# A change to a kernel

A Trainium2 kernel in Tile. Each change is traced through the code before it is run; then its result is given, and at the end why.

## The inputs

From the reference program:

~~~python
D_MODEL = 1024
BATCH = 1
SEQ = 512
DEPTH = 2
GRID_W = 64
D_GROUP = 256
N_GROUPS = 4
D_MIX = N_GROUPS * D_GROUP
HEAD_DIM = 64
CONV_A_WIDTH = 31
CONV_B_WIDTH = 3
SWA_Q_HEADS = D_GROUP // HEAD_DIM
SWA_KV_HEADS = 2
SWA_WINDOW = 128
SWA_BLOCK = 128
NA_HEADS = D_GROUP // HEAD_DIM
NA_KH_MAX = 8
NA_KW = 16
ROPE_THETA = 10000.0
EPS = 1e-6
NEG_INF = -1e30
SPLIT_SIZES = (
    D_GROUP, D_GROUP, D_GROUP,
    D_GROUP, D_GROUP, D_GROUP, D_GROUP,
    SWA_Q_HEADS * HEAD_DIM, SWA_KV_HEADS * HEAD_DIM,
    SWA_KV_HEADS * HEAD_DIM, D_GROUP,
    NA_HEADS * HEAD_DIM, NA_HEADS * HEAD_DIM,
    NA_HEADS * HEAD_DIM, D_GROUP,
)
D_IN = sum(SPLIT_SIZES)
POOL_GROUPS = 4
POOL_GROUP_DIM = D_MODEL // 16
POOL_WIDTH = POOL_GROUPS * POOL_GROUP_DIM
POOL_WINDOWS = (2, 4, 8, 16)
MLA_HEADS = 8
MLA_NOPE_DIM = D_MODEL // 16
MLA_ROPE_DIM = D_MODEL // 32
MLA_V_DIM = D_MODEL // 16
MLA_Q_RANK = 3 * D_MODEL // 8
MLA_KV_RANK = D_MODEL // 4
Q_BLOCK = 128
LRU_HEADS = 4
def setup_inputs(seed=0):
    out = dict(first_inputs(seed))
    for name, value in second_inputs(seed + 1).items():
        if name != "x":
            out[name + "_2"] = value
    return out
def setup_inputs(seed=0):
    import zlib
    import numpy as np
    out = dict(_drawn_inputs(seed))
    spreads = {}
    factors = {'conv_a_b': 4.096,
     'ln_a_g': 3.239,
     'ln_a_b': 8.0,
     'swa_sink': 8.0,
     'na_rpb': 8.0,
     'g_q_2': 8.0,
     'g_kv_2': 6.788,
     'b_lru_a_2': 48.336,
     'b_lru_x_2': 23.309,
     'b_gate_2': 8.0}
    for name, (base, spread) in spreads.items():
        noise = np.random.default_rng([zlib.crc32(name.encode()), seed]).standard_normal(out[name].shape)
        drawn = base * np.exp(spread * noise) if base else spread * noise
        out[name] = __import__('jax').numpy.asarray(drawn.astype(out[name].dtype))
    for name, factor in factors.items():
        out[name] = (out[name] * factor).astype(out[name].dtype)
    return out
~~~

## The kernel

This version passes the check below. Parts that the changes do not touch are left out, as marked.

~~~python
from contextlib import ExitStack
import numpy as np
import concourse.bass as bass
import concourse.tile as tile
from concourse import mybir
from concourse._compat import with_exitstack
F32 = mybir.dt.float32
F32R = mybir.dt.float32r
I32 = mybir.dt.int32
AF = mybir.ActivationFunctionType
ALU = mybir.AluOpType
PSUM = bass.MemoryType.PSUM
P = 128
S = 512
D = 1024
KD = D // P
DEPTH = 2
EPS = 1e-6
NEG = -1e30
FLOOR = -3.0e38
CH = 1024
WORK = 8
PROBS = 2
RAW, WBUF = 2, 3
FIRST = (14, 15)
AU, AV, AZ, BB, BC, BX, BZ, CQ, CK, CV, CZ, DQ, DK, DV, DZ = 0, 2, 4, 6, 8, 10, 12, 14, 16, 17, 18, 20, 22, 24, 26
SWA_ORDER = (0, 2, 1, 3)
_VECS = [
    ("norm_g", DEPTH, D), ("conv_a_b", DEPTH, 256), ("ln_a_g", DEPTH, 256), ("ln_a_b", DEPTH, 256),
    ("final_norm_g", 1, D), ("g_mix_2", DEPTH, D), ("pool_scale_2", DEPTH, 256), ("g_q_2", DEPTH, 384),
    ("g_kv_2", DEPTH, 256), ("conv_b_2", DEPTH, 256), ("b_lru_a_2", DEPTH, 256), ("b_lru_x_2", DEPTH, 256),
    ("lru_lambda_2", DEPTH, 256), ("b_gate_2", DEPTH, 3072), ("g_ffn_2", DEPTH, D),
]
_CONVS = [("conv_a_w", DEPTH, 31), ("conv_b_w", DEPTH, 3), ("conv_w_2", DEPTH, 4)]
HEADED = ("w_pool_grp_2", "w_lru_a_2", "w_lru_x_2")
VCOL = {}
_n = 0
for _name, _l, _w in _VECS:
    VCOL[_name] = (_n, _w // P)
    _n += _l * _w // P
for _name, _l, _w in _CONVS:
    VCOL[_name] = (_n, 2 * _w)
    _n += _l * 2 * _w
NVEC = _n
@with_exitstack
def two_blocks(ctx: ExitStack, tc: tile.TileContext, g: dict):
    nc = tc.nc
    V, A, G, T = nc.vector, nc.scalar, nc.gpsimd, nc.tensor
    cst = ctx.enter_context(tc.tile_pool(name="cst", bufs=1))
    wp = ctx.enter_context(tc.tile_pool(name="wp", bufs=1))
    ap_ = ctx.enter_context(tc.tile_pool(name="act", bufs=1))
    ps = ctx.enter_context(tc.tile_pool(name="ps", bufs=1, space=PSUM))
    cnt = [0]
    def uniq(n):
        cnt[0] += 1
        return f"{n}_{cnt[0]}"
    def work(n="w", shape=(P, S), dt=F32):
        return ap_.tile(list(shape), dt, tag="work", name=uniq(n), bufs=WORK)
    def gate(n="g", shape=(P, S), dt=F32):
        return ap_.tile(list(shape), dt, tag="gate", name=uniq(n), bufs=16)
    def hl(n="hl", dt=F32R):
        return ap_.tile([P, S], dt, tag="hl", name=uniq(n), bufs=32)
    def small(n="s", dt=F32):
        return ap_.tile([P, 8], dt, tag="small", name=uniq(n), bufs=24)
    def mmps(n="mm"):
        return ps.tile([P, S], F32, tag="mm", name=uniq(n), bufs=3)
    def auxps(n="aux"):
        return ps.tile([P, S], F32, tag="t", name=uniq(n), bufs=2)
    def scps(n="sc"):
        return ps.tile([P, S], F32, tag="sc", name=uniq(n), bufs=2)
    def tps(n="t"):
        return ps.tile([P, S], F32, tag="t", name=uniq(n), bufs=2)
    def ops(n="o"):
        return ps.tile([P, S], F32, tag="o", name=uniq(n), bufs=1)
    x = [ap_.tile([P, S], F32, tag=f"x{k}", name=f"x{k}", bufs=1) for k in range(KD)]
    vec = cst.tile([P, NVEC], F32, name="vec")
    nc.sync.dma_start(out=vec, in_=g["vec"])
    nc.sync.dma_start(out=x[0], in_=g["xT"][0:P, :])
    def col(name, l, c):
        o, w = VCOL[name]
        o += l * w + c
        return vec[:, o : o + 1]
    def const(name, shape):
        t = cst.tile(list(shape), F32, name="c_" + name)
        nc.sync.dma_start(out=t, in_=g[name])
        return t
    ones = cst.tile([P, 1], F32, name="ones")
    G.memset(ones, 1.0)
    ones_r = cst.tile([P, P], F32R, name="ones_r")
    A.activation(ones_r, ones.to_broadcast([P, P]), AF.Copy)
    def split(src, hi, lo, scale=None, n=None):
        if scale is None:
            A.activation(hi, src, AF.Copy)
            V.tensor_tensor(lo, src, hi.bitcast(F32), op=ALU.subtract)
        else:
            A.activation(hi, src, AF.Copy, scale=scale)
            V.scalar_tensor_tensor(lo, src, scale, hi.bitcast(F32), op0=ALU.mult, op1=ALU.subtract)
    def split_tile(src, scale=None, n="h"):
        hi, lo = hl(n + "h"), hl(n + "l")
        split(src, hi, lo, scale)
        return hi, lo
    def weights(dram, kk, m):
        n = kk * m
        raw = wp.tile([P, CH], F32, tag="raw", name=uniq("raw"), bufs=RAW)
        nc.sync.dma_start(out=raw[:, :n], in_=dram)
        hi = wp.tile([P, CH], F32R, tag="whi", name=uniq("whi"), bufs=WBUF)
        lo = wp.tile([P, CH], F32R, tag="wlo", name=uniq("wlo"), bufs=WBUF)
        split(raw[:, :n], hi[:, :n], lo[:, :n])
        h = hi[:, :n].rearrange("p (k m) -> p k m", k=kk)
        l = lo[:, :n].rearrange("p (k m) -> p k m", k=kk)
        return h, l
    def mm3(out, terms, first=True, last=True):
        n = len(terms)
        for i, ((wh, wl), (xh, xl)) in enumerate(terms):
            T.matmul(out, lhsT=wh, rhs=xh, start=(first and i == 0), stop=False)
            T.matmul(out, lhsT=wh, rhs=xl, start=False, stop=False)
            T.matmul(out, lhsT=wl, rhs=xh, start=False, stop=(last and i == n - 1))
    def gemm(dram, xs, order=None):
        kk = len(xs)
        h, l = weights(dram, kk, P)
        out = mmps()
        mm3(out, [((h[:, k, :], l[:, k, :]), xs[k]) for k in order or range(kk)])
        return out
    def ahead(drams, xs, banks):
        outs = [bank() for bank in banks]
        ws = [weights(d, KD, P) for d in drams[:2]]
        for ks in (range(KD - 1), range(KD - 1, KD)):
            for out, (h, lo) in zip(outs, ws):
                for k in ks:
                    mm3(out, [((h[:, k, :], lo[:, k, :]), xs[k])], k == 0, k == KD - 1)
        h, lo = weights(drams[2], KD, P)
        mm3(outs[2], [((h[:, k, :], lo[:, k, :]), xs[k]) for k in range(KD)])
        return outs
    def token_sums(parts):
        p = auxps("ss")
        for b in range(4):
            for i, t in enumerate(parts):
                T.matmul(p[:, b : b + 1], lhsT=t[:, b * P : (b + 1) * P], rhs=ones,
                         start=(i == 0), stop=(i == len(parts) - 1))
        return p[:, :4]
    def mean_eps(ss, n):
        v = small("v")[:, : ss.shape[1]]
        V.tensor_scalar(v, ss, 1.0 / n, EPS, op0=ALU.mult, op1=ALU.add)
        return v
    def rsqrt(v):
        y, t = small("y")[:, : v.shape[1]], small("t")[:, : v.shape[1]]
        V.tensor_scalar(y.bitcast(I32), v.bitcast(I32), 1, None, op0=ALU.arith_shift_right)
        V.tensor_scalar(y.bitcast(I32), y.bitcast(I32), -1.0, float(0x5F3759DF), op0=ALU.mult, op1=ALU.add)
        for _ in range(3):
            V.tensor_tensor(t, y, y, op=ALU.mult)
            V.scalar_tensor_tensor(t, t, -0.5, v, op0=ALU.mult, op1=ALU.mult)
            V.scalar_tensor_tensor(y, t, 1.5, y, op0=ALU.add, op1=ALU.mult)
        return y
    def spread(y, n="rstd"):
        yh, yl = small("yh", dt=F32R)[:, :4], small("yl", dt=F32R)[:, :4]
        V.tensor_copy(yh, y)
        V.tensor_tensor(yl, y, yh.bitcast(F32), op=ALU.subtract)
        p = auxps("sp")
        dh, dl = work("dh", dt=F32R), work("dl", dt=F32R)
        for b in range(4):
            V.tensor_scalar(dh[:, b * P : (b + 1) * P], ident, yh[:, b : b + 1].bitcast(F32), None, op0=ALU.mult)
        for b in range(4):
            V.tensor_scalar(dl[:, b * P : (b + 1) * P], ident, yl[:, b : b + 1].bitcast(F32), None, op0=ALU.mult)
        T.matmul(p, lhsT=ones_r, rhs=dh, start=True, stop=False)
        T.matmul(p, lhsT=ones_r, rhs=dl, start=False, stop=True)
        r = ap_.tile([P, S], F32, tag="rstd", name=uniq(n), bufs=3)
        A.activation(r, p, AF.Copy)
        return r
    def rstd_of(parts, n):
        return spread(rsqrt(mean_eps(token_sums(parts), n)))
    class SumSq:
        def __init__(self, eng=G):
            self.acc, self.last, self.eng = None, None, eng
        def add(self, src, scale=1.0):
            sq = work("sq")[:, : src.shape[1]]
            A.activation(sq, src, AF.Square, scale=scale)
            if self.last is not None:
                if self.acc is None:
                    self.acc = self.last
                else:
                    new = work("sqa")[:, : src.shape[1]]
                    self.eng.tensor_tensor(new, self.acc, self.last, op=ALU.add)
                    self.acc = new
            self.last = sq
        def parts(self):
            if self.acc is None:
                return [self.last]
            new = work("sqa")[:, : self.last.shape[1]]
            V.tensor_tensor(new, self.acc, self.last, op=ALU.add)
            return [new]
    def transpose_into(out, in_):
        T.matmul(out, lhsT=in_, rhs=ident, is_transpose=True, start=True, stop=True)
    def rope(t, cos, sin, out, copy):
        rot = work("rot")
        for r in range(4):
            copy(rot[32 * r : 32 * r + 32], t[32 * (r ^ 1) : 32 * (r ^ 1) + 32])
        V.tensor_tensor(rot, rot, sin, op=ALU.mult)
        V.tensor_tensor(out, t, cos, op=ALU.mult)
        V.tensor_tensor(out, out, rot, op=ALU.add)
    def acopy(out, in_):
        A.activation(out, in_, AF.Copy)
    class Probs:
        def __init__(self, keys):
            self.keys = keys
            self.off = [0]
            for b0, b1 in keys:
                self.off.append(self.off[-1] + (b1 - b0) * P)
        def rows(self, i):
            return self.p[:, self.off[i] : self.off[i + 1]]
        def block(self, i, b):
            o = self.off[i] + (b - self.keys[i][0]) * P
            return self.p[:, o : o + P]
        def softmax(self, score, mask_of, scale, sinks=None, norm=A):
            self.p = ap_.tile([P, 10 * P], F32, tag="prob", name=uniq("p"), bufs=PROBS)
            m, sm = small("m")[:, :4], small("sm")[:, :4]
            for i, (b0, b1) in enumerate(self.keys):
                sc = scps()
                n = (b1 - b0) * P
                score(sc[:, :n], i, b0, b1)
                V.tensor_tensor_reduce(out=self.rows(i), in0=sc[:, :n], in1=mask_of(i), scale=1.0, scalar=FLOOR,
                                       op0=ALU.add, op1=ALU.max, accum_out=m[:, i : i + 1])
                if i == 1:
                    yield
            nm = small("nm")[:, :4]
            if sinks is None:
                V.tensor_scalar(nm, m, -scale, None, op0=ALU.mult)
            else:
                V.tensor_scalar(nm, m, -scale, sinks[1], op0=ALU.mult, op1=ALU.min)
            yield
            for i in range(4):
                A.activation(self.rows(i), self.rows(i), AF.Exp, bias=nm[:, i : i + 1], scale=scale,
                             accum_out=sm[:, i : i + 1])
            if sinks is not None:
                es = small("es")[:, :4]
                A.activation(es, nm, AF.Exp, bias=sinks[0])
# ... lines 236 to 238 left out
            for i in range(4):
                if norm is A:
                    A.activation(self.rows(i), self.rows(i), AF.Copy, scale=rs[:, i : i + 1])
                else:
                    V.tensor_scalar(self.rows(i), self.rows(i), rs[:, i : i + 1], None, op0=ALU.mult)
            yield
    def pv_pair(heads, out):
        keys = heads[0][0].keys
        blocks = [(i, b) for i, (b0, b1) in enumerate(keys) for b in range(b0, b1)]
        for u in range(0, len(blocks), 2):
            pt = tps()
            at = {}
            for j, (pr, _) in enumerate(heads):
                for e, (i, b) in enumerate(blocks[u : u + 2]):
                    at[j, e] = slice((2 * j + e) * P, (2 * j + e + 1) * P)
                    transpose_into(pt[:, at[j, e]], pr.block(i, b))
            t = ap_.tile([P, S], F32, tag="pth", name=uniq("pt"), bufs=4)
            A.activation(t, pt, AF.Copy)
            for e, (i, b) in enumerate(blocks[u : u + 2]):
                for j, (_, v) in enumerate(heads):
# ... lines 259 to 262 left out
    def gated(z_ps, R):
        z = work("z")
        V.tensor_tensor(z, z_ps, R, op=ALU.mult)
        t = work("tz")
        A.activation(t, z, AF.Tanh, scale=0.5)
        zz = work("zz")
        V.scalar_tensor_tensor(zz, t, 1.0, z, op0=ALU.add, op1=ALU.mult)
        return zz
    def scaled(p, R, n="e", alloc=work):
        t = alloc(n)
        V.tensor_tensor(t, p, R, op=ALU.mult)
        return t
    first_w, first, xs = {}, {}, []
    for k in range(KD):
        if k:
            nc.sync.dma_start(out=x[k], in_=g["xT"][k * P : (k + 1) * P, :])
        if k < len(FIRST):
            first_w[FIRST[k]] = weights(g["w_in"][0, FIRST[k]], KD, P)
            first[FIRST[k]] = mmps()
        xs.append(split_tile(x[k], col("norm_g", 0, k), "x"))
    for j in range(KD + len(FIRST) - 1):
        for i, c in enumerate(FIRST):
            k = j - i
            if 0 <= k < KD:
                h, lo = first_w[c]
                mm3(first[c], [((h[:, k, :], lo[:, k, :]), xs[k])], k == 0, k == KD - 1)
    ident = const("ident", (P, P))
    sq = SumSq(V)
    for k in range(KD):
        sq.add(x[k])
    hvec = cst.tile([P, NVEC], F32, name="hvec")
    V.tensor_scalar(hvec, vec, 0.5, None, op0=ALU.mult)
    def hcol(name, l, c):
        o, w = VCOL[name]
        o += l * w + c
        return hvec[:, o : o + 1]
    R = rstd_of(sq.parts(), D)
    class Side:
        def __init__(self, pieces):
            self.pieces, self.got = dict(pieces), {}
            self.order = [n for n, _ in pieces]
        def __getitem__(self, name):
            if name not in self.got:
                self.got[name] = self.pieces[name]()
            return self.got[name]
        def beside(self, main, steps, taps=(), per=0):
            taps = iter(taps)
            done = 0
            for n, _ in enumerate(main):
                while done < len(self.order) and done * steps <= n * len(self.order):
                    self[self.order[done]]
                    done += 1
                for _ in range(per):
                    next(taps, lambda: None)()
            for name in self.order:
                self[name]
    for l in range(DEPTH):
        def proj(c):
            return first.pop(c) if c in first else gemm(g["w_in"][l, c], xs)
        y = [None] * 8
        def finish_y(c, src):
            y[c] = split_tile(src, None, "y")
        def values(t, alloc, n):
            tp = tps()
            for b in range(4):
                transpose_into(tp[:, b * P : (b + 1) * P], t[:, b * P : (b + 1) * P])
            v = alloc(n)
            A.activation(v, tp, AF.Copy)
            return v
        def queries(t, alloc, n):
            out = []
            for j in range(2):
                q = alloc(n)
                a, b = slice(64 * j, 64 * j + 64), slice(64 - 64 * j, 128 - 64 * j)
                split(t[a], q[a], q[b])
                out.append(q)
            return out
        def keys(t, alloc, n):
            out = []
            for j in range(2):
                h, lo = alloc(n), alloc(n)
                a, b = slice(64 * j, 64 * j + 64), slice(64 - 64 * j, 128 - 64 * j)
                A.activation(h[a], t[a], AF.Copy)
                A.activation(h[b], t[a], AF.Copy)
                V.tensor_tensor(lo[a], t[a], h[a].bitcast(F32), op=ALU.subtract)
                V.tensor_tensor(lo[b], t[a], h[a].bitcast(F32), op=ALU.subtract)
                out.append((h, lo))
            return out
        def band(i):
            return max(i - 1, 0), min(i + 2, 4)
        band_keys = [band(i) for i in range(4)]
        def scores(q, k, j):
            def f(out, i, b0, b1):
                for part in range(2):
                    T.matmul(out, lhsT=q[j][:, i * P : (i + 1) * P], rhs=k[j][part][:, b0 * P : b1 * P],
                             start=(part == 0), stop=(part == 1))
            return f
        def swa_m(i):
            b0, b1 = band(i)
            return swa_mask[:, (b0 - i + 1) * P : (b1 - i + 1) * P]
        def g32(n):
            return gate(n, dt=F32R)
        ts = [scaled(proj(CQ + c), R, "cq") for c in range(2)]
# ... lines 366 to 368 left out
        if l == 0:
            swa_mask = const("swa_mask", (P, 3 * P))
            sink = cst.tile([P, 2 * 4], F32, name="sink")
            nc.sync.dma_start(out=sink, in_=g["sink"].to_broadcast([P, 8]))
            nsink = cst.tile([P, 2 * 4], F32, name="nsink")
# ... lines 374 to 385 left out
        def tap(acc, pad, c, k):
            V.scalar_tensor_tensor(acc, pad[:, k : k + S], hcol("conv_a_w", l, c * 31 + k), acc,
                                   op0=ALU.mult, op1=ALU.add)
        for c in range(2):
# ... lines 390 to 393 left out
            pad = ap_.tile([P, S + 64], F32, tag="pad", name=uniq("pad"), bufs=3)
# ... lines 395 to 397 left out
            acc = ap_.tile([P, S], F32, tag="hc", name=uniq("hc"), bufs=2)
# ... lines 399 to 416 left out
        def scaled_tiles(p, n):
            t = work(n)
            V.tensor_tensor(t.rearrange("p (j r c) -> p r j c", j=4, r=8), p.rearrange("p (r j c) -> p r j c", j=4, r=8),
                            R.rearrange("p (r j c) -> p r j c", j=4, r=8), op=ALU.mult)
            return t
# ... lines 422 to 436 left out
        def biases(c):
            out = []
            for h in (2 * c, 2 * c + 1):
                mid, ends = gate("bmid"), gate("bends")
                nc.sync.dma_start(out=mid[:, :384], in_=g["rpb"][l, h, :, :384])
                nc.sync.dma_start(out=ends, in_=g["rpb"][l, h, :, 384:])
                out.append((mid, ends))
            return out
        def scaled_keys(c):
            t = scaled_tiles(proj(DK + c), "dkr")
            A.activation(t, t, AF.Copy, scale=0.125)
            return keys(t, g32, "dk")
        def conv_b(c):
            xb = scaled(proj(BX + c), R, "bx")
            cb = scaled(proj(BC + c), R, "bc")
            pad = ap_.tile([P, S + 64], F32, tag="pad", name=uniq("padb"), bufs=3)
            G.memset(pad[:, :1], 0.0)
            G.memset(pad[:, S + 1 : S + 2], 0.0)
            V.tensor_tensor(pad[:, 1 : S + 1], cb, xb, op=ALU.mult)
            return pad
        def gate_b(c):
            pad = side["xb", c]
            acc = work("convb")
            V.tensor_scalar(acc, pad[:, 0:S], col("conv_b_w", l, c * 3), None, op0=ALU.mult)
            for k in range(1, 3):
                V.scalar_tensor_tensor(acc, pad[:, k : k + S], col("conv_b_w", l, c * 3 + k), acc,
                                       op0=ALU.mult, op1=ALU.add)
            bg = scaled(proj(BB + c), R, "bb")
            V.tensor_tensor(bg, acc, bg, op=ALU.mult)
            return bg
        def finish_b(c):
            zz = gated(proj(BZ + c), R)
            V.tensor_tensor(zz, side["hb", c], zz, op=ALU.mult)
            finish_y(2 + c, zz)
# ... lines 471 to 487 left out
        def finish_a(c):
            side["ln", 0]
            zz = gated(proj(AZ + c), R)
            V.tensor_tensor(zz, hc[c], zz, op=ALU.mult)
            finish_y(c, zz)
# ... lines 493 to 505 left out
        def attention():
            yield from swa(side)
            yield from na(side)
        side.beside(attention(), 52, taps, 2)
        sq = SumSq()
        last = l == DEPTH - 1
# ... lines 512 to 525 left out
        first = dict(zip(cs, ahead([g["w_in_2"][0, c] if last else g["w_in"][l + 1, c] for c in cs], xs, (scps, scps, ops))))
        v1 = mean_eps(token_sums(sq.parts()), D)
        if not last:
            R = spread(rsqrt(v1))
        else:
# ... lines 531 to 533 left out
            R = spread(rsqrt(v2))
# ... lines 535 to 541 left out
    sp4 = cst.tile([P, nl], F32, name="sp4")
    t0, t1, t2, t3 = (cst.tile([P, nl], F32, name=f"spt{i}") for i in range(4))
    A.activation(t0, lam, AF.Abs)
    A.activation(t0, t0, AF.Exp, scale=-1.0)
    V.tensor_scalar(t1, t0, 2.0, None, op0=ALU.add)
    V.reciprocal(t1, t1)
    V.tensor_tensor(t1, t0, t1, op=ALU.mult)
    V.tensor_tensor(t2, t1, t1, op=ALU.mult)
    V.memset(t3, 1.0 / 19)
    for k in range(17, 0, -2):
        V.tensor_tensor(t3, t3, t2, op=ALU.mult)
        V.tensor_scalar(t3, t3, 1.0 / k, None, op0=ALU.add)
    V.tensor_tensor(t3, t3, t1, op=ALU.mult)
    V.tensor_scalar(t0, lam, -1.0, 0.0, op0=ALU.mult, op1=ALU.max)
    V.scalar_tensor_tensor(sp4, t3, 2.0, t0, op0=ALU.mult, op1=ALU.add)
    V.tensor_scalar(sp4, sp4, 4.0, None, op0=ALU.mult)
    invc = cst.tile([P, 2, 16], F32, name="invc")
    nc.sync.dma_start(out=invc, in_=g["invc"])
    for l in range(DEPTH):
        bdt = cst.tile([P, 6, P], F32, tag="bd", name=uniq("bd"), bufs=1)
        nc.sync.dma_start(out=bdt, in_=g["bd"][l])
        bd = {(n, c): bdt[:, 2 * i + c, :] for i, n in enumerate(HEADED) for c in range(2)}
        def proj(c):
            return first.pop(c) if c in first else gemm(g["w_in_2"][l, c], xs)
        cos, sin = gate("cos"), gate("sin")
        nc.sync.dma_start(out=cos, in_=g["cos32"])
        nc.sync.dma_start(out=sin, in_=g["sin32"])
        kl, sqk = [], SumSq()
        for c in range(2):
            t = scaled(proj(5 + c), R, "kl")
            sqk.add(t)
            kl.append(t)
        Rk = rstd_of(sqk.parts(), 256)
        ql, sqq = [], SumSq()
        for c in range(3):
            t = scaled(proj(2 + c), R, "ql")
            sqq.add(t)
            ql.append(split_tile(t, col("g_q_2", l, c), "q"))
        Rq = rstd_of(sqq.parts(), 384)
        ckv = []
        for c in range(2):
            V.tensor_tensor(kl[c], kl[c], Rk, op=ALU.mult)
            ckv.append(split_tile(kl[c], col("g_kv_2", l, c), "c"))
        kr = scaled(proj(7), R, "kr")
        krr = work("krr")
        rope(kr, cos, sin, krr, acopy)
        v = [ap_.tile([P, S], F32, tag="hc", name=uniq("v"), bufs=2) if tt < 2 else hl("v", F32) for tt in range(4)]
        def values():
            vh, vl = weights(g["w_v"][l], 2, S)
            for tt in range(4):
                ts = slice(tt * P, (tt + 1) * P)
                p = mmps("vps")
                mm3(p, [((ckv[k][0][:, ts], ckv[k][1][:, ts]), (vh[:, k, :], vl[:, k, :])) for k in range(2)])
                A.activation(v[tt], p, AF.Copy)
        q, kt, qr = {}, {}, {}
        def qk(c):
            for j in range(2):
                q[2 * c + j], kt[2 * c + j] = gate("q"), gate("k")
            if c % 2 == 0:
                t = scaled(gemm(g["w_q"][l, 4 + c // 2], ql), Rq, "qr")
                qr[c // 2] = work("qrr")
                rope(t, cos, sin, qr[c // 2], acopy)
            for j in range(2):
                V.tensor_copy(q[2 * c + j][64:], qr[c // 2][64 * (c % 2) : 64 * (c % 2) + 64])
            p = gemm(g["w_q"][l, c], ql)
            for j in range(2):
                V.tensor_tensor(q[2 * c + j][0:64], p[64 * j : 64 * j + 64], Rq[64 * j : 64 * j + 64], op=ALU.mult)
            p = gemm(g["w_k"][l, c], ckv)
            for j in range(2):
                A.activation(kt[2 * c + j][0:64], p[64 * j : 64 * j + 64], AF.Copy)
                A.activation(kt[2 * c + j][64:], krr[64 * j : 64 * j + 64], AF.Copy)
        yo = []
        def mla(c):
            heads = []
            for h in (2 * c, 2 * c + 1):
                def score(out, i, b0, b1):
                    T.matmul(out, lhsT=q[h][:, i * P : (i + 1) * P], rhs=kt[h][:, b0 * P : b1 * P], start=True, stop=True)
                pr = Probs([(0, i + 1) for i in range(4)])
                yield from pr.softmax(score, lambda i: mla_mask[:, (3 - i) * P :], 96 ** -0.5, norm=V)
                heads.append((pr, lambda b, h=h: v[b][:, 64 * h : 64 * h + 64]))
            o = ops()
            yield from pv_pair(heads, o)
            ot = work("ot")
            A.activation(ot, o, AF.Copy)
            yo.append(split_tile(ot, None, "o"))
        ypool = {}
        def pool(c):
            pu = ap_.tile([P, S + 64], F32, tag="pad", name=uniq("padp"), bufs=3)
# ... lines 630 to 633 left out
            w = 1
            wins = (2, 4) if c == 0 else (8, 16)
            while w < wins[1]:
                nxt = ap_.tile([P, S + 64], F32, tag="pad", name=uniq("padd"), bufs=3)
# ... lines 638 to 641 left out
                for j in range(2):
                    if w == wins[j]:
# ... lines 644 to 646 left out
                        V.tensor_scalar(mixed[r0 : r0 + 64, 16:], cur[r0 : r0 + 64, 32 : S + 16], 1.0 / w, None,
                                        op0=ALU.mult)
            V.tensor_tensor(mixed, mixed, pu[:, 16 : S + 16], op=ALU.subtract)
            p = auxps("pool")
            T.matmul(p, lhsT=bd["w_pool_grp_2", c], rhs=mixed, start=True, stop=True)
            t = work("yp")
            A.activation(t, p, AF.Copy, scale=col("pool_scale_2", l, c))
            ypool[c] = split_tile(t, None, "yp")
        ylru, lru = {}, {}
        def lru_in(c):
            pu = ap_.tile([P, S + 64], F32, tag="pad", name=uniq("padl"), bufs=3)
            G.memset(pu[:, :3], 0.0)
            V.tensor_tensor(pu[:, 3 : S + 3], proj(8 + c), R, op=ALU.mult)
            u = work("u")
            V.tensor_scalar(u, pu[:, 0:S], col("conv_w_2", l, c * 4), col("conv_b_2", l, c), op0=ALU.mult, op1=ALU.add)
            for k in range(1, 4):
                V.scalar_tensor_tensor(u, pu[:, k : k + S], col("conv_w_2", l, c * 4 + k), u, op0=ALU.mult, op1=ALU.add)
            p = auxps("ga")
            T.matmul(p, lhsT=bd["w_lru_a_2", c], rhs=u, start=True, stop=True)
            tr = work("tr")
            A.activation(tr, p, AF.Tanh, bias=hcol("b_lru_a_2", l, c), scale=0.5)
            p = auxps("gx")
            T.matmul(p, lhsT=bd["w_lru_x_2", c], rhs=u, start=True, stop=True)
            ti = work("ti")
            A.activation(ti, p, AF.Tanh, bias=hcol("b_lru_x_2", l, c), scale=0.5)
            V.scalar_tensor_tensor(ti, ti, 1.0, u, op0=ALU.add, op1=ALU.mult)
            V.tensor_scalar(tr, tr, 1.0, sp4[:, 2 * l + c : 2 * l + c + 1], op0=ALU.add, op1=ALU.mult)
            a = work("a")
            A.activation(a, tr, AF.Exp, scale=-1.0)
            A.activation(tr, tr, AF.Tanh)
            a2 = ap_.tile([P, S + 64], F32, tag="pad", name=uniq("a2"), bufs=3)[:, :S]
            A.activation(a2, a, AF.Square)
            V.scalar_tensor_tensor(a2, a2, 1.0, tr, op0=ALU.add, op1=ALU.mult)
            lru[c] = (a, a2, ti)
        def lru_scan():
            for c in range(2):
                a2 = lru[c][1]
                A.activation(a2, a2, AF.Sqrt, scale=0.25)
            for c in range(2):
                a, a2, ti = lru[c]
                V.tensor_tensor(ti, ti, a2, op=ALU.mult)
                V.tensor_tensor_scan(a2, a, ti, 0.0, op0=ALU.mult, op1=ALU.add)
                ylru[c] = split_tile(a2, None, "yl")
        tg1 = {}
        def gate_of(i, m, alloc):
            lg = scaled(proj(10 + 8 * i + m), R, "lg")
            t = alloc("tg")
            A.activation(t, lg, AF.Tanh, bias=hcol("b_gate_2", l, 8 * i + m), scale=0.5)
            return t
        def early_gate(m):
            tg1[m] = gate_of(1, m, gate)
        pieces = [(("pool", c), lambda c=c: pool(c)) for c in range(2)] + [(("lru", c), lambda c=c: lru_in(c)) for c in range(2)]
        pieces += [(("scan", 0), lru_scan)]
        pieces += [(("gate", m), lambda m=m: early_gate(m)) for m in range(KD)]
        side = Side(pieces)
        def heads():
            for c in range(4):
                for i, _ in enumerate(mla(c)):
                    yield
                    if i == 4 and c < 2:
                        qk(c + 2)
                        yield
        side["pool", 0]
        values()
        qk(0)
        side["pool", 1]
        qk(1)
        side.beside(heads(), 42)
        mg = []
        for m in range(KD):
            tg = {0: gate_of(0, m, work), 2: gate_of(2, m, work), 1: tg1[m]}
            h, lo = weights(g["w_br"][l, m], 8, P)
            acc = None
            for i, k0, ops_ in ((0, 0, ypool), (2, 6, ylru), (1, 2, yo)):
                p = mmps("br")
                mm3(p, [((h[:, k0 + k, :], lo[:, k0 + k, :]), ops_[k]) for k in range(len(ops_))])
                t = work("mgt")
                V.scalar_tensor_tensor(t, tg[i], 1.0, p, op0=ALU.add, op1=ALU.mult)
                if acc is None:
                    acc = t
                else:
                    V.tensor_tensor(acc, acc, t, op=ALU.add)
            hi, lo = gate("mh", dt=F32R), gate("ml", dt=F32R)
            split(acc, hi, lo)
            mg.append((hi, lo))
        sq = SumSq()
        hs = []
        for m in range(KD):
            p = gemm(g["w_out_2"][l, m], mg)
            V.scalar_tensor_tensor(x[m], p, 0.5, x[m], op0=ALU.mult, op1=ALU.add)
            sq.add(x[m])
            hs.append(split_tile(x[m], col("g_ffn_2", l, m), "h"))
        sums = sq
        sq = SumSq()
        nxs = []
        last = l == DEPTH - 1
        for qt in range(4):
            f = []
            for c in range(8):
                p = gemm(g["w_ff1_2"][l, 8 * qt + c], hs)
                t = work("relu")
                A.activation(t, p, AF.Relu)
                V.tensor_tensor(t, t, t, op=ALU.mult)
                hi, lo = gate("fh", dt=F32R), gate("fl", dt=F32R)
                split(t, hi, lo)
                f.append((hi, lo))
                if qt == 0 and c == 1:
                    rf = rsqrt(mean_eps(token_sums(sums.parts()), D))
                    V.tensor_tensor(rf, rf, rf, op=ALU.mult)
                    Rf2 = spread(rf)
            if last and qt == 3:
                break
            for m in range(KD):
                p = gemm(g["w_ff2_2"][l, qt, m], f)
                t = work("ff")
                V.tensor_tensor(t, p, Rf2, op=ALU.mult)
                V.tensor_tensor(x[m], x[m], t, op=ALU.add)
                if qt == 3:
                    sq.add(x[m])
                    nxs.append(split_tile(x[m], col("g_mix_2", l + 1, m), "x"))
        if not last:
            xs = nxs
            first = dict(zip((5, 6, 2), ahead([g["w_in_2"][l + 1, c] for c in (5, 6, 2)], xs, (scps, scps, ops))))
            R = rstd_of(sq.parts(), D)
    gf = []
    for h in range(2):
        t = ap_.tile([P, S + 64], F32, tag="pad", name=uniq("gf"), bufs=3)[:, :S]
        nc.sync.dma_start(out=t, in_=g["g_final"][:, h * S : (h + 1) * S].to_broadcast([P, S]))
        gf.append(t)
    ss = small("ssh")
    first_half = []
    for h in range(2):
        ws = []
        for k in range(0, KD, 2):
            raw = wp.tile([P, CH], F32, tag="raw", name=uniq("raw"), bufs=RAW)
            nc.sync.dma_start(out=raw.rearrange("p (j m) -> p j m", j=2), in_=g["w_last"][:, h, k : k + 2])
            ws += [split_tile(raw[:, S * i : S * i + S], None, "wf") for i in range(2)]
        for b in range(4):
            ts = slice(b * P, (b + 1) * P)
            tp = scps()
            for j in range(4):
                transpose_into(tp[:, j * P : (j + 1) * P], x[4 * h + j][:, ts])
            xt = work("xt")
            A.activation(xt, tp, AF.Copy)
            p = mmps("last")
            mm3(p, [((f[k][0][:, ts], f[k][1][:, ts]), ws[k]) for k in range(KD)])
            if h == 0 and b % 2 == 0:
                pair = ap_.tile([P, 10 * P], F32, tag="prob", name=uniq("yh"), bufs=PROBS)
            yh = pair[:, S * (b % 2) : S * (b % 2) + S] if h == 0 else xt
            V.scalar_tensor_tensor(yh, p, rf[:, b : b + 1], xt, op0=ALU.mult, op1=ALU.add)
            sq = work("sq")
            A.activation(sq, yh, AF.Square, accum_out=ss[:, 4 * h + b : 4 * h + b + 1])
            (V, G)[h].tensor_tensor(yh, yh, gf[h], op=ALU.mult)
            if h == 0:
                first_half.append(yh)
                continue
            v = small("v")[:, :1]
            V.tensor_tensor(v, ss[:, b : b + 1], ss[:, 4 + b : 5 + b], op=ALU.add)
            r = rsqrt(mean_eps(v, D))
            o0 = first_half[b]
            V.tensor_scalar(yh, yh, r, None, op0=ALU.mult)
            A.activation(o0, o0, AF.Copy, scale=r)
            nc.sync.dma_start(out=g["out"][ts, S:], in_=yh)
            nc.sync.dma_start(out=g["out"][ts, :S], in_=o0)
def _tiled(w, cols=None):
    n, k, e = w.shape
    return w.reshape(n, k // P, P, e // P, P).transpose(0, 3, 2, 1, 4)
def _rope_tables(half):
    pos = np.arange(S, dtype=np.float32)
    d = 2 * half
    inv = (10000.0 ** (-np.arange(0, d, 2, dtype=np.float32).astype(np.float64) / d)).astype(np.float32)
    ang = (pos[:, None] * inv[None, :]).astype(np.float32).astype(np.float64)
    c, s = np.cos(ang).astype(np.float32).T, np.sin(ang).astype(np.float32).T
    sign = np.where(np.arange(P) // 32 % 2 == 0, -1.0, 1.0).astype(np.float32)[:, None]
    return np.tile(c, (P // half, 1)), np.tile(s, (P // half, 1)) * sign
def _constants():
# ... lines 823 to 835 left out
def _pack(a):
    cols = []
    for name, l, w in _VECS:
        cols.append(a[name].reshape(l * w // P, P).T)
    for name, l, w in _CONVS:
        cols.append(a[name].reshape(l, w, 2, P).transpose(3, 0, 2, 1).reshape(P, l * 2 * w))
    return np.concatenate(cols, axis=1)
def _layout(a):
    d = {"xT": a["x"][0].T, "vec": _pack(a)}
    heads = [64 * h + i for h in SWA_ORDER for i in range(64)]
    cols = np.arange(3584)
    cols[1792:2048] = 1792 + np.array(heads)
    cols[2304:2560] = 2304 + np.array(heads)
    d["w_in"] = _tiled(a["w_in"][:, :, cols])
    rows = np.arange(D)
    rows[512:768] = 512 + np.array(heads)
    d["w_out"] = _tiled(a["w_out"][:, rows, :])
    d["sink"] = a["swa_sink"].reshape(1, 8)
    pad = np.concatenate([a["na_rpb"], np.full((DEPTH, 4, 15, 1), NEG, np.float32)], axis=3)
    qr, qc = np.arange(P)[:, None] // 16, np.arange(P)[:, None] % 16
    rows, cols = [], []
    for j, tiles in ((1, (0, 1, 2)), (0, (0, 1)), (3, (2, 3))):
        key = np.concatenate([np.arange(P) + P * t for t in tiles])[None, :]
        kr, kc = key % P // 16, 16 * (key // P) + key % 16
        c0 = np.clip(16 * j + qc - 8, 0, 48)
        ok = (kc >= c0) & (kc < c0 + 16)
        rows.append(np.broadcast_to(kr - qr + 7, ok.shape))
        cols.append(np.where(ok, np.clip(kc - 16 * j - qc, -15, 15) + 15, 31))
    d["rpb"] = pad[:, :, np.concatenate(rows, axis=1), np.concatenate(cols, axis=1)]
    w = a["w_in_2"]
    k1, k2 = w[..., 896:912], w[..., 912:928]
    z = np.zeros_like(k1)
    d["w_in_2"] = _tiled(np.concatenate([w[..., :896], k1, z, k2, z, z, k1, z, k2, w[..., 928:]], axis=2))
    wq = a["w_q_up_2"].reshape(DEPTH, 384, 8, 96)
    d["w_q"] = _tiled(np.concatenate([wq[..., :64].reshape(DEPTH, 384, 512), wq[..., 64:].reshape(DEPTH, 384, 4, 2, 2, 16).transpose(0, 1, 2, 4, 3, 5).reshape(DEPTH, 384, 256)], axis=2))
    wk = a["w_kv_up_2"].reshape(DEPTH, 256, 8, 128)
    d["w_k"] = _tiled(wk[..., :64].reshape(DEPTH, 256, 512))
    d["w_v"] = wk[..., 64:].reshape(DEPTH, 2, P, 512).transpose(0, 2, 1, 3)
    d["w_br"] = _tiled(np.concatenate([a["w_pool_proj_2"], a["w_mla_o_2"], a["w_lru_proj_2"]], axis=1))
    d["w_out_2"] = _tiled(a["w_out_2"])
    d["w_ff1_2"] = _tiled(a["w_ff1_2"])
    d["w_ff2_2"] = a["w_ff2_2"].reshape(DEPTH, 4, 8, P, 8, P).transpose(0, 1, 4, 3, 2, 5)
    d["w_last"] = a["w_ff2_2"][-1, 3 * D :].reshape(KD, P, 2, S).transpose(1, 2, 0, 3)
    d["g_final"] = a["g_final_2"].reshape(1, D)
    bd = np.zeros((DEPTH, P, 6, P), np.float32)
    for i, n in enumerate(HEADED):
        for h in range(4):
            r = slice(64 * (h % 2), 64 * (h % 2) + 64)
            bd[:, r, 2 * i + h // 2, r] = a[n][:, h]
    d["bd"] = bd
    d.update(_constants())
    return {n: np.ascontiguousarray(v) for n, v in d.items()}
def kernel(**inputs):
    import concourse.bacc as bacc
    from concourse.bass_utils import run_bass_kernel_spmd
    arrays = _layout({n: np.asarray(v) for n, v in inputs.items()})
    nc = bacc.Bacc("TRN2", target_bir_lowering=False, num_devices=1)
    g = {}
    for n, v in arrays.items():
        g[n] = nc.dram_tensor("in_" + n, v.shape, mybir.dt.from_np(v.dtype), kind="ExternalInput").ap()
    g["out"] = nc.dram_tensor("out", (S, D), F32, kind="ExternalOutput").ap()
    with tile.TileContext(nc) as tc:
        two_blocks(tc, g)
    r = run_bass_kernel_spmd(nc, [{"in_" + n: v for n, v in arrays.items()}], core_ids=[0])
    return r.results[0]["out"][None]
~~~

## The check

Each version is built for the chip and then run in the instruction-level simulator with its race detector on. The run must end, and the outputs must be finite and agree with the reference within bounds. A version can fail by a data race, a semaphore race, a deadlock, NaN or inf, wrong values, a read of memory that it has not written, or a refusal by the build. The simulator fills memory that was never written with NaN and refuses most reads of bytes that still belong to an earlier tile. Tile gives a tile its slot at its first write; tiles of one tag take their slots in the order in which the code first writes them, while other ready work may be reordered; a deadlock over slots is found when the kernel is built.

## Change 1, to the kernel above

~~~diff
--- before.py
+++ after.py
@@ -12,6 +12,7 @@
 PSUM = bass.MemoryType.PSUM
 P = 128
 S = 512
+HS = S // 2
 D = 1024
 KD = D // P
 DEPTH = 2
@@ -21,7 +22,7 @@
 CH = 1024
 WORK = 8
 PROBS = 2
-RAW, WBUF = 2, 3
+RAW, WBUF = 4, 4
 FIRST = (14, 15)
 AU, AV, AZ, BB, BC, BX, BZ, CQ, CK, CV, CZ, DQ, DK, DV, DZ = 0, 2, 4, 6, 8, 10, 12, 14, 16, 17, 18, 20, 22, 24, 26
 SWA_ORDER = (0, 2, 1, 3)
@@ -121,6 +122,78 @@
         out = mmps()
         mm3(out, [((h[:, k, :], l[:, k, :]), xs[k]) for k in order or range(kk)])
         return out
+    def moving_parts(b1, b2, odd, o):
+        d1, d2 = work("d1"), work("d2")
+        V.tensor_tensor(d1[:, :HS], b1[:, HS:], b1[:, :HS], op=ALU.subtract)
+        V.tensor_tensor(d1[:, HS:], b2[:, HS:], d1[:, :HS], op=ALU.subtract)
+        V.tensor_tensor(d2[:, :HS], b2[:, HS:], b1[:, HS:], op=ALU.subtract)
+        V.tensor_tensor(d2[:, HS:], b2[:, :HS], d1[:, HS:], op=ALU.subtract)
+        split(b1[:, :HS], odd[0][:, o : o + HS], odd[1][:, o : o + HS])
+        out = [tuple(t[:, o : o + HS] for t in odd)]
+        for t in (b2, d1, d2):
+            pair = split_tile(t, None, "h")
+            out += [tuple(p[:, :HS] for p in pair), tuple(p[:, HS:] for p in pair)]
+        return dict(zip((1, 2, 3, 5, 6, 7, 4), out))
+    class Unit:
+        def __init__(self, w1, w2, hs):
+            self.w, self.hs = (w1, w2), hs
+        def product(self, out, n, wt, first, last):
+            h, lo = wt
+            for j in range(4):
+                ks = slice(j * P, (j + 1) * P)
+                xh, xl = self.hs[j][n]
+                T.matmul(out, lhsT=h[:, ks], rhs=xh, start=(first and j == 0), stop=False)
+                T.matmul(out, lhsT=h[:, ks], rhs=xl, start=False, stop=False)
+                T.matmul(out, lhsT=lo[:, ks], rhs=xh, start=False, stop=(last and j == 3))
+        def load(self):
+            def parts(src, n=CH, tags=("whi", "wlo"), pool=wp, bufs=WBUF):
+                hi = pool.tile([P, n], F32R, tag=tags[0], name=uniq("uh"), bufs=bufs)
+                lo = pool.tile([P, n], F32R, tag=tags[1], name=uniq("ul"), bufs=bufs)
+                split(src, hi, lo)
+                return [(hi[:, i : i + S], lo[:, i : i + S]) for i in range(0, n, S)]
+            raws = []
+            for w in self.w:
+                raw = wp.tile([P, CH], F32, tag="raw", name=uniq("raw"), bufs=RAW)
+                nc.sync.dma_start(out=raw.rearrange("p (k m) -> p k m", k=KD), in_=w)
+                raws.append(raw)
+            a11, a12 = raws[0][:, :S], raws[0][:, S:]
+            a21, a22 = raws[1][:, :S], raws[1][:, S:]
+            s1 = ap_.tile([P, 10 * P], F32, tag="prob", name=uniq("s1"), bufs=PROBS)[:, :CH]
+            s2 = ap_.tile([P, 10 * P], F32, tag="prob", name=uniq("s2"), bufs=PROBS)[:, :CH]
+            G.tensor_tensor(s1[:, :S], a21, a22, op=ALU.add)
+            G.tensor_tensor(s1[:, S:], s1[:, :S], a11, op=ALU.subtract)
+            G.tensor_tensor(s2[:, :S], a12, s1[:, S:], op=ALU.subtract)
+            G.tensor_tensor(s2[:, S:], a11, a21, op=ALU.subtract)
+            w = self.wt = {}
+            w[1], w[2] = parts(raws[0])
+            w[5], w[6] = parts(s1)
+            w[3], w[7] = parts(s2)
+            (w[4],) = parts(a22, S, ("pth", "pth"), ap_, 4)
+        def keep(self, p):
+            t = work("keep")[:, :HS]
+            A.activation(t, p, AF.Copy)
+            return t
+        def one(self):
+            self.load()
+            self.a, b, self.c = mmps("ua")[:, :HS], tps("ub")[:, :HS], scps("uc")[:, :HS]
+            self.top, self.bottom = work("top"), work("bottom")
+            self.product(self.a, 1, self.wt[1], True, True)
+            p1 = self.keep(self.a)
+            self.product(b, 2, self.wt[2], True, True)
+            V.tensor_tensor(self.top[:, :HS], b, p1, op=ALU.add)
+            self.product(self.c, 5, self.wt[5], True, True)
+            self.p5 = self.keep(self.c)
+        def two(self):
+            self.product(self.a, 6, self.wt[6], False, True)
+            p16 = self.keep(self.a)
+            self.product(self.c, 3, self.wt[3], False, True)
+            V.tensor_tensor(self.top[:, HS:], self.c, p16, op=ALU.add)
+        def three(self):
+            self.product(self.a, 7, self.wt[7], False, True)
+            V.tensor_tensor(self.bottom[:, HS:], self.a, self.p5, op=ALU.add)
+        def four(self):
+            self.product(self.a, 4, self.wt[4], False, True)
+            A.activation(self.bottom[:, :HS], self.a, AF.Relu)
     def ahead(drams, xs, banks):
         outs = [bank() for bank in banks]
         ws = [weights(d, KD, P) for d in drams[:2]]
@@ -730,34 +803,56 @@
             split(acc, hi, lo)
             mg.append((hi, lo))
         sq = SumSq()
-        hs = []
+        hs, halves, odd = [], [], None
         for m in range(KD):
             p = gemm(g["w_out_2"][l, m], mg)
             V.scalar_tensor_tensor(x[m], p, 0.5, x[m], op0=ALU.mult, op1=ALU.add)
             sq.add(x[m])
-            hs.append(split_tile(x[m], col("g_ffn_2", l, m), "h"))
+            t = work("hf")
+            A.activation(t, x[m], AF.Copy, scale=col("g_ffn_2", l, m))
+            halves.append(t)
+            if m % 2:
+                if m % 4 == 1:
+                    odd = hl("hah"), hl("hal")
+                hs.append(moving_parts(halves[m - 1], t, odd, m // 2 % 2 * HS))
         sums = sq
         sq = SumSq()
         nxs = []
         last = l == DEPTH - 1
-        for qt in range(4):
-            f = []
-            for c in range(8):
-                p = gemm(g["w_ff1_2"][l, 8 * qt + c], hs)
-                t = work("relu")
-                A.activation(t, p, AF.Relu)
-                V.tensor_tensor(t, t, t, op=ALU.mult)
-                hi, lo = gate("fh", dt=F32R), gate("fl", dt=F32R)
-                split(t, hi, lo)
-                f.append((hi, lo))
-                if qt == 0 and c == 1:
-                    rf = rsqrt(mean_eps(token_sums(sums.parts()), D))
-                    V.tensor_tensor(rf, rf, rf, op=ALU.mult)
-                    Rf2 = spread(rf)
+        units = [Unit(g["w_ff1_2"][l, 2 * u], g["w_ff1_2"][l, 2 * u + 1], hs) for u in range(16)]
+        def relu2(t, n):
+            if n:
+                V.scalar_tensor_tensor(t, t, 0.0, t, op0=ALU.max, op1=ALU.mult)
+            else:
+                A.activation(t, t, AF.Relu)
+                A.activation(t, t, AF.Square)
+            hi, lo = gate("fh", dt=F32R), gate("fl", dt=F32R)
+            split(t, hi, lo)
+            return hi, lo
+        f = {}
+        for u in range(17):
+            if u < 16:
+                units[u].one()
+            if u == 0:
+                rf = rsqrt(mean_eps(token_sums(sums.parts()), D))
+                V.tensor_tensor(rf, rf, rf, op=ALU.mult)
+                Rf2 = spread(rf)
+            if u:
+                units[u - 1].three()
+            if u < 16:
+                units[u].two()
+                f[2 * u] = relu2(units[u].top, 0)
+            if u:
+                units[u - 1].four()
+                f[2 * u - 1] = relu2(units[u - 1].bottom, 1)
+            if u % 4 or not u:
+                continue
+            qt = u // 4 - 1
+            fq = [f[8 * qt + c] for c in range(8)]
             if last and qt == 3:
                 break
             for m in range(KD):
-                p = gemm(g["w_ff2_2"][l, qt, m], f)
+                p = gemm(g["w_ff2_2"][l, qt, m], fq)
                 t = work("ff")
                 V.tensor_tensor(t, p, Rf2, op=ALU.mult)
                 V.tensor_tensor(x[m], x[m], t, op=ALU.add)
@@ -789,7 +884,7 @@
             xt = work("xt")
             A.activation(xt, tp, AF.Copy)
             p = mmps("last")
-            mm3(p, [((f[k][0][:, ts], f[k][1][:, ts]), ws[k]) for k in range(KD)])
+            mm3(p, [((fq[k][0][:, ts], fq[k][1][:, ts]), ws[k]) for k in range(KD)])
             if h == 0 and b % 2 == 0:
                 pair = ap_.tile([P, 10 * P], F32, tag="prob", name=uniq("yh"), bufs=PROBS)
             yh = pair[:, S * (b % 2) : S * (b % 2) + S] if h == 0 else xt
@@ -873,7 +968,7 @@
     d["w_v"] = wk[..., 64:].reshape(DEPTH, 2, P, 512).transpose(0, 2, 1, 3)
     d["w_br"] = _tiled(np.concatenate([a["w_pool_proj_2"], a["w_mla_o_2"], a["w_lru_proj_2"]], axis=1))
     d["w_out_2"] = _tiled(a["w_out_2"])
-    d["w_ff1_2"] = _tiled(a["w_ff1_2"])
+    d["w_ff1_2"] = _tiled(a["w_ff1_2"])[:, :, :, [0, 2, 4, 6, 1, 3, 5, 7], :]
     d["w_ff2_2"] = a["w_ff2_2"].reshape(DEPTH, 4, 8, P, 8, P).transpose(0, 1, 4, 3, 2, 5)
     d["w_last"] = a["w_ff2_2"][-1, 3 * D :].reshape(KD, P, 2, S).transpose(1, 2, 0, 3)
     d["g_final"] = a["g_final_2"].reshape(1, D)
@@ -889,7 +984,7 @@
     import concourse.bacc as bacc
     from concourse.bass_utils import run_bass_kernel_spmd
     arrays = _layout({n: np.asarray(v) for n, v in inputs.items()})
-    nc = bacc.Bacc("TRN2", target_bir_lowering=False, num_devices=1)
+    nc = bacc.Bacc("TRN2", target_bir_lowering=False, num_devices=1, dynamic_dma_scratch_size=1024)
     g = {}
     for n, v in arrays.items():
         g[n] = nc.dram_tensor("in_" + n, v.shape, mybir.dt.from_np(v.dtype), kind="ExternalInput").ap()
~~~

### Trace

1. The diff, in order.
 - `HS = 256`; `RAW, WBUF = 4, 4` (tags `raw`, `whi`, `wlo`).
 - `moving_parts`: tags `work` (`d1`, `d2`) and `hl`.
 - `Unit`: tags `raw`, `prob`, `whi`, `wlo`, `pth`, `work`; PSUM tags `mm`, `t`, `sc`.
 - The `g_ffn_2` loop: `hf` in `work`, then `moving_parts` per pair of blocks.
 - The ff1 loop becomes `for u in range(17)`, with outputs in tag `gate`; ff2 and the last product read `fq`.
 - The host reorders the K blocks of `w_ff1_2`; the DMA scratch becomes 1024.

2. Is the algebra right? The reorder `[0, 2, 4, 6, 1, 3, 5, 7]` puts even K blocks in `raw[:, :S]` and odd ones in `raw[:, S:]`. Pair j of `hs` holds x blocks 2j (`b1`) and 2j+1 (`b2`), so the blocks match.
 - Moving side: T1 = B12-B11, T2 = B22-T1, T3 = B22-B12, and the fourth is B21-T2. The list order B11, B21, B22, T1, T2, T3, T4 meets the keys `(1, 2, 3, 5, 6, 7, 4)`.
 - Weights: S1 = A21+A22, S2 = S1-A11, S4 = A12-S2, S3 = A11-A21, under keys 5, 6, 3, 7; A22 is key 4.
 - Outputs: top left P1+P2; top right (P5+P3)+(P1+P6); bottom right (P1+P6+P7)+P5; bottom left P1+P6+P7+P4, where the sign sits in B21-T2. These are the four Winograd outputs.

3. Does resuming an accumulation after `stop=True` lose the sum? `self.a` starts with `first=True` once and then gets `first=False` for products 6, 7 and 4. The PSUM page of the Trainium skill says that `last_mm` has no observable effect and that, PE transposes of 1- or 2-byte elements apart, only a first matmul in that bank clears the written bits. Each PSUM tile is `[P, S]` F32, a full 2 KiB bank, so no other group clears them. The reads by `keep` are ordered by Tile. The sum survives.

4. Activation: `relu2(top, 0)` is Relu then Square. `relu2(bottom, 1)` is max(t,0)*t, and on the half already passed through Relu this still gives the square. Both give relu squared.

5. New operands: `V.tensor_tensor(self.top[:, :HS], b, p1, ...)` has one PSUM input, and so do the two others of that form. `G.tensor_tensor` on `s1` and `s2` touches SBUF only. Every half of `top` and `bottom` is written before `relu2` reads it. Nothing here is illegal.

6. Space, in bytes per partition.
 - Act pool: x 16384, work 16384, gate 32768, hl 65536, small 768, rstd 6144, prob 10240, pth 8192, pad 6912, hc 4096: 167424.
 - wp: 3 tags x 4 x 4096 = 49152, giving 216576.
 - Printed constants (vec and hvec 2384, ones 4, ones_r 512, ident 512, swa_mask 1536, sinks 64, sp4 and temporaries 80, bd 3072, invc 128): 8292, giving 224868.
 - 224 KiB is 229376; less the 1024 scratch it is 228352, leaving 3484. `mla_mask` is allocated in left-out lines; its use spans 4*P columns, 2048 bytes if F32. That leaves 1436 before padding. Tight, with no overflow shown.

7. Slots of `hl` (32): each pair makes 6 tiles from `b2`, `d1`, `d2`, and each two pairs share 2 `odd` tiles: 24 + 4 = 28. The earlier `ypool`, `yo`, `ylru` end with the `w_br` products. `nxs` come after unit 15's last product at u=16. No cycle.

8. Slots of `whi` (4): three per unit. At `one(u+1)` only the (3,7) tile of unit u is still wanted, by `three`; 1 + 3 = 4. For `pth`, two per unit are held until `four` one trip later: 4 of 4. For `mm` (3), at u=4 the `ua` of unit 4 is held across the ff2 gemms, leaving two banks taken from the free pool.

9. Slots of `work` (8): a trip first writes p1, top, p5, then bottom of the prior unit, then p16; with the prior p5 at most six are held. In the `g_ffn_2` loop, acc, last, two `hf`, `d1`, `d2` make six. These close.

10. Slots of `gate`: `bufs=16`, unchanged, and each `relu2` takes two (`hi, lo = gate("fh", dt=F32R), gate("fl", dt=F32R)`). The old loop made 8 pairs, exactly 16, and consumed them before the next quarter. In which order are they first written now?
 - u=0: f[0]. 2 slots.
 - u=1: f[2], then f[1]. 6 slots.
 - u=2: f[4], f[3]. 10 slots.
 - u=3: f[6], f[5]. 14 slots.
 - u=4: `f[2 * u] = relu2(units[u].top, 0)` makes f[8]: 16 slots. Then `f[2 * u - 1] = relu2(units[u - 1].bottom, 1)` makes f[7], which needs slots 17 and 18.
 The `mg` tiles, 16 gates too, are free after `w_out_2` and are not counted.

11. Can any of the 16 be released before f[7] is written? f[0] to f[6] are read by `gemm(g["w_ff2_2"][l, qt, m], fq)` with `fq = [f[8 * qt + c] for c in range(8)]`, for all eight m. Each gemm ends its PSUM group with k=7, which is f[7]. Eight partial groups cannot stay open in three `mm` banks, so the eighth gemm cannot read f[0] before earlier gemms finish with f[7]. f[8] is first read at qt=1, whose `fq` also needs f[9] to f[15], later still in the same tag.

12. Could the scheduler write f[7] before f[8]? Tiles of one tag are first written in code order, and f[8] precedes f[7] in the code. So f[7] waits for a gate slot, every holder waits for the qt=0 gemms, and those wait for f[7]. The cycle is closed in layer 0 at u=4, whatever the timing.

13. The remaining places: the last product reads `fq`, which is assigned before the `break`, and `rf` is set at u=0. Neither adds a fault.

14. Weighing: the algebra, accumulation and operands hold; space is tight but not shown to overflow. The shortage of two `gate` slots at u=4 is certain on every schedule and would be met while the kernel is built. The forecast is a deadlock over slots.

Verdict before the run: it deadlocks (chance of passing: 4 in 100).

### Result

The version deadlocked.

~~~text
DeadlockException: Deadlock detected!
Tile padp_2316_11403 (needed by I-11404, InstMemset from kernel.py::703) is waiting for a slot of tag 'pad' of pool 'act' (bufs=3); all of that tag's slots are held by padd_2284_11278, padd_2285_11283, padp_2278_11243.
Tile fh_1732_8190 (needed by I-8192, InstActivation from kernel.py::94) is waiting for a slot of tag 'gate' of pool 'act' (bufs=16); all of that tag's slots are held by fh_1636_7646, fh_1658_7764, fh_1660_7782, fh_1682_7900, fh_1684_7918, fh_1706_8036, fh_1708_8054, fh_1730_8172, fl_1637_7647, fl_1659_7765, fl_1661_7783, fl_1683_7901, fl_1685_7919, fl_1707_8037, fl_1709_8055, fl_1731_8173.
Tile mm_1747_8268 (needed by I-8269, InstMatmult from kernel.py::116) is waiting for a slot of tag 'mm' of pool 'ps' (bufs=3); all of that tag's slots are held by mm_1737_8200, mm_1742_8234, ua_1722_8084.
Tile whi_1755_8332 (needed by I-8334, InstActivation from kernel.py::94) is waiting for a slot of tag 'whi' of pool 'wp' (bufs=4); all of that tag's slots are held by whi_1735_8196, whi_1740_8230, whi_1745_8264, whi_1750_8298.
Tile raw_1774_8466 (needed by I-8467, InstDMACopy from kernel.py::157) is waiting for a slot of tag 'raw' of pool 'wp' (bufs=4); all of that tag's slots are held by raw_1754_8330, raw_1759_8364, raw_1764_8398, raw_1769_8432.
If the tiles on a line above must be live at the same time, raise bufs= for their tag or give some of them another tag.
  line 992, in kernel: with tile.TileContext(nc) as tc:
~~~

## Trying a fix

Steps 10 to 12 already found it: fh_1732 is the hi tile of f[7] at u=4, and fh_1730/fl_1731 are f[8], the last of the 16 `gate` holders. The `mm`, `whi` and `raw` lines show stalled ff2 gemms. f[7] must be first-written before f[8].

~~~diff
--- before.py
+++ after.py
@@ -842,8 +842,9 @@
             if u < 16:
                 units[u].two()
-                f[2 * u] = relu2(units[u].top, 0)
             if u:
                 units[u - 1].four()
                 f[2 * u - 1] = relu2(units[u - 1].bottom, 1)
+            if u < 16:
+                f[2 * u] = relu2(units[u].top, 0)
             if u % 4 or not u:
                 continue
~~~

At u=4, f[7] takes slots 15 and 16, so the qt=0 gemms can finish; f[8] then waits only for f[0]. The pattern repeats at u=8 and 12. Meanwhile `top` and `p5` of unit 4 keep two of eight `work` slots and its `ua` one of three `mm` banks, leaving room for ff2. The remaining risks are a hidden fault in space, in the resumed PSUM accumulation or in rounding. Chance of passing: 82 in 100.

The patched version stopped with an error in the simulator.

~~~text
RuntimeError: I-7617: start=False matmul into ua_1617_7529 outside an open accumulation group in that PSUM bank (none started, already stopped, or the data belongs to another group): missing start=True?
~~~

### A second try, on top of the first

The first fault is gone: the build ended, and a fault that the deadlock hid now shows. In `one`, product 1 closes its group in `self.a` with `stop=True`; `two` then issues product 6 into that `ua` tile with `first=False`, so its first matmul has `start=False` with no group open. Step 3 argued that the sum survives on the chip, but the simulator refuses the sequence. Products 7 and 4 on `self.a`, and 3 on `self.c` after product 5, repeat the slip. Every product therefore needs a closed group of its own, with the sums made in SBUF. Dropping the early stops would instead make `keep` read an open group, which no printed line of the kernel does. The `keep` tile of product 1 can hold P1+P6, then P1+P6+P7.

~~~diff
--- before.py
+++ after.py
@@ -179,20 +179,22 @@
             self.top, self.bottom = work("top"), work("bottom")
             self.product(self.a, 1, self.wt[1], True, True)
-            p1 = self.keep(self.a)
+            self.p = self.keep(self.a)
             self.product(b, 2, self.wt[2], True, True)
-            V.tensor_tensor(self.top[:, :HS], b, p1, op=ALU.add)
+            V.tensor_tensor(self.top[:, :HS], b, self.p, op=ALU.add)
             self.product(self.c, 5, self.wt[5], True, True)
             self.p5 = self.keep(self.c)
         def two(self):
-            self.product(self.a, 6, self.wt[6], False, True)
-            p16 = self.keep(self.a)
-            self.product(self.c, 3, self.wt[3], False, True)
-            V.tensor_tensor(self.top[:, HS:], self.c, p16, op=ALU.add)
+            self.product(self.a, 6, self.wt[6], True, True)
+            V.tensor_tensor(self.p, self.a, self.p, op=ALU.add)
+            self.product(self.c, 3, self.wt[3], True, True)
+            V.tensor_tensor(self.top[:, HS:], self.c, self.p5, op=ALU.add)
+            V.tensor_tensor(self.top[:, HS:], self.top[:, HS:], self.p, op=ALU.add)
         def three(self):
-            self.product(self.a, 7, self.wt[7], False, True)
-            V.tensor_tensor(self.bottom[:, HS:], self.a, self.p5, op=ALU.add)
+            self.product(self.a, 7, self.wt[7], True, True)
+            V.tensor_tensor(self.p, self.a, self.p, op=ALU.add)
+            V.tensor_tensor(self.bottom[:, HS:], self.p, self.p5, op=ALU.add)
         def four(self):
-            self.product(self.a, 4, self.wt[4], False, True)
-            A.activation(self.bottom[:, :HS], self.a, AF.Relu)
+            self.product(self.a, 4, self.wt[4], True, True)
+            V.tensor_tensor(self.bottom[:, :HS], self.a, self.p, op=ALU.add)
     def ahead(drams, xs, banks):
         outs = [bank() for bank in banks]
~~~

Every product now starts and stops its own group, and Tile makes each overwrite of `self.a` or `self.c` wait for the earlier read. The four outputs keep their sums, and `relu2(bottom, 1)` clamps both halves. `self.p` lives until `four`, but `p16` is gone: at most six `work` tiles per trip, and three held across ff2. What remains is rounding in the seven-product form and faults not yet reached in the run. Chance of passing: 85 in 100.

The patched version passed the check.

The run confirms both patches together, in the simulator; the patched version was not run on a chip. The swap cures the slot fault. "Every product therefore needs a closed group of its own" is too strong: the run shows only that closed groups suffice here. The second patch really removes the resumed groups, giving up the running sums in PSUM for four more `V.tensor_tensor` calls per unit.

## Why change 1 failed

The rule that decides the deadlock is stated with the check: tiles of one tag are first written in code order, so a later group's tile that the code writes early cannot be overtaken by one that the current group still needs. Before the change, all eight pairs of a quarter were written and read before the next quarter's first pair, so 16 slots were enough. The build stops while the instructions are being ordered, so no program exists and nothing reaches a chip.

The second fault has its own rule, from the simulator's message: its check of accumulation groups wants a matmul with `start=False` to fall in a group that is still open in its bank. The kernel's `mm3` kept to it, with one start and one stop around each sum. On a chip, by the PSUM page of the Trainium skill, `last_mm` closes nothing and the written bits stay set, so the resumed sum would add. What was refused is the group bookkeeping, not a sum shown to be wrong.

The trace in hindsight. Step 10 decided the deadlock with its count of 2, 6, 10, 14, 16 slots and f[7] still to come; steps 11 and 12 close the cycle and hold.

Step 3 argued from the written bits, which holds for a chip, but did not ask whether the simulator checks accumulation groups. Step 14's "the algebra, accumulation and operands hold" is therefore too wide for this check: the run after the first try refused the resumed sum.

Step 6 recounts to 224868 and 3484 bytes; it rested on left-out lines for `mla_mask`. The pass of the patched version settles the doubt on space and, in the simulator only, the one on the algebra of step 2. It does not bear on the resumed sums, which that version no longer has. The failing version itself was not run past the build.

To carry over. When a change pipelines a loop and writes the next group's first tile before the current group's last, list that tag's first writes in code order and count them against `bufs`. Here a group already filled all 16 slots, so one early pair closed the cycle. When a sum is resumed in PSUM, also check that no earlier `stop=True` has closed its group: what the chip would add, the check may still refuse.
